# A change to a kernel

A Trainium2 kernel in raw Bass. Each change is traced through the code before it is run; then its result is given, and at the end why.

## The inputs

From the reference program:

~~~python
D_MODEL = 1024
BATCH = 1
SEQ = 256
DEPTH = 2
D_FF = 2816
GDN_HEADS = 8
GDN_DK = 128
GDN_DV = 128
CONV_K = 4
CHUNK = 64
MLA_HEADS = 8
Q_LORA = 384
KV_LORA = 256
QK_NOPE = 128
QK_ROPE = 64
V_HEAD = 128
ROPE_THETA = 10000.0
Q_BLOCK = 128
EPS = 1e-6
N_MOD = 9
GDN_QK = GDN_HEADS * GDN_DK
GDN_V = GDN_HEADS * GDN_DV
GDN_CONV_C = 2 * GDN_QK + GDN_V
MLA_QK = QK_NOPE + QK_ROPE
IN_SIZES = (GDN_CONV_C, GDN_V, GDN_HEADS, GDN_HEADS, Q_LORA, KV_LORA, QK_ROPE, D_MODEL, D_MODEL)
N_IN = GDN_CONV_C + GDN_V + 2 * GDN_HEADS + Q_LORA + KV_LORA + QK_ROPE + 2 * D_MODEL
MEM_LEN = 256
RMS_EPS = 1e-6
NEG_INF = -1e30
FOX_HEAD_DIM = 64
FOX_HEADS = (D_MODEL // 2) // FOX_HEAD_DIM
DIFF_QK_DIM = 64
DIFF_V_DIM = 2 * DIFF_QK_DIM
DIFF_HEADS = (D_MODEL // 2) // DIFF_V_DIM
ATTN_IN_WIDTH = 3 * FOX_HEADS * FOX_HEAD_DIM + FOX_HEADS + DIFF_HEADS * (4 * DIFF_QK_DIM + DIFF_V_DIM)
MLSTM_HEADS = 4
MLSTM_V_DIM = D_MODEL // MLSTM_HEADS
MLSTM_QK_DIM = MLSTM_V_DIM // 2
def setup_inputs(seed=0):
    out = dict(first_inputs(seed))
    for name, value in second_inputs(seed + 1).items():
        if name != "x":
            out[name + "_2"] = value
    return out
def setup_inputs(seed=0):
    import zlib
    import numpy as np
    out = dict(_drawn_inputs(seed))
    spreads = {}
    factors = {'mla_q_lat_gain': 7.07,
     'mla_kv_lat_gain': 3.098,
     'mla_q_norm': 7.186,
     'mla_k_norm': 7.267,
     'mix_norm_2': 4.035,
     'xattn_norm_2': 8.0,
     'mem_norm_2': 8.0,
     'ffn_norm_2': 4.45,
     'diff_lq2_2': 4.779,
     'diff_lk2_2': 8.0,
     'diff_subln_2': 7.915,
     'mlstm_b_i_2': 8.0,
     'mlstm_head_norm_2': 8.0,
     'ffn_conv_b_2': 4.237,
     'final_norm_2': 2.812}
    for name, (base, spread) in spreads.items():
        noise = np.random.default_rng([zlib.crc32(name.encode()), seed]).standard_normal(out[name].shape)
        drawn = base * np.exp(spread * noise) if base else spread * noise
        out[name] = __import__('jax').numpy.asarray(drawn.astype(out[name].dtype))
    for name, factor in factors.items():
        out[name] = (out[name] * factor).astype(out[name].dtype)
    return out
~~~

## The kernel

This version passes the check below. Parts that the changes do not touch are left out, as marked.

~~~python
from contextlib import ExitStack
import math
import numpy as np
import concourse.bass as bass
from concourse import mybir
F32 = mybir.dt.float32
I32 = mybir.dt.int32
ALU = mybir.AluOpType
ACT = mybir.ActivationFunctionType
AXX = mybir.AxisListType.X
P = 128
T = 256
# ... lines 13 to 16 left out
NF = DFF // P
# ... lines 18 to 59 left out
_C2 = dict(mix=8, xattn=8, mem=8, ffn=8, cw=3 * 44, cb=44)
# ... lines 61 to 83 left out
EVENTS = ("slab_used", "bank_free", "products_for_dve", "products_for_act", "operands_of_dve", "operands_of_act",
          "inputs_for_act", "functions_for_dve", "squares_summed", "norm_summed")
class Count:
    def __init__(self):
        self.seen = {n: 0 for n in EVENTS}
    def value(self, name, more=0):
        return self.seen[name] + more
    def next(self, name, n=1):
        self.seen[name] += n
        return self.seen[name]
def build(nc, wstream, astream, crow, xT, memT, pos, par1, par2, pars, const, outT):
    ctx = ExitStack()
    with ctx:
# ... lines 97 to 122 left out
        psum = ctx.enter_context(nc.psum_tensor("psum", [P, 8, 512], F32))
# ... lines 124 to 136 left out
        def S(name, j=0):
# ... lines 138 to 217 left out
        def bank(b, n=1, w=512):
            return psum[:, b:b + n, 0:w]
        slab_used = sem("slab_used")
        bank_free = sem("bank_free")
        products_for_dve = sem("products_for_dve")
# ... lines 223 to 225 left out
        operands_of_act = sem("operands_of_act")
# ... lines 227 to 250 left out
        rows_free = sem("rows_free")
        rows_in = sem("rows_in")
        inputs_in = sem("inputs_in")
        mem_in = sem("mem_in")
        y_out = sem("y_out")
        fills_ready = sem("fills_ready")
        arena_free = sem("arena_free")
        result_ready = sem("result_ready")
        def col(at, b, n=1):
            return small[:, at + b:at + b + n]
        def heads_plan(kind):
            u = []
            if kind == "mla":
                for i in range(MH):
                    u.append(dict(maps=[([qn[:, i], qg[:, i // 2]], [kn[:, i], krs[:, i]])],
                                  v=[[vm[:, t, i * P:(i + 1) * P]] for t in range(2)], out=[qn[:, i]],
                                  causal=True, kind=kind, start=True, stop=True))
            if kind == "fox":
                for i in range(FH):
                    u.append(dict(maps=[([qa[:, i // 2]], [kz[:, i]])],
                                  v=[[va[:, t, i]] for t in range(2)], out=[h[:, i // 2]] if i % 2 else [],
                                  causal=True, kind=kind, start=i % 2 == 0, stop=i % 2 == 1))
            if kind == "diff":
                for i in range(DH):
                    u.append(dict(maps=[([qa[:, 4 + i]], [kz[:, 8 + 2 * i]]),
                                        ([qa[:, 4 + i]], [kz[:, 9 + 2 * i]])],
                                  v=[[vd[:, t, i]] for t in range(2)], out=[h[:, 4 + i]],
                                  causal=True, kind=kind, start=True, stop=True))
            if kind == "mlstm":
                for i in range(LH):
                    u.append(dict(maps=[([qa[:, i]], [qa[:, 4 + i]])],
                                  v=[[xv[:, t, i * 256 + j * P:i * 256 + (j + 1) * P] for j in range(2)]
                                     for t in range(2)], out=[h[:, 2 * i], h[:, 2 * i + 1]],
                                  causal=True, kind=kind, start=True, stop=True))
            if kind == "mem":
                for i in range(XH):
                    u.append(dict(maps=[([xq[:, 2 * i], xq[:, 2 * i + 1]], [xk[:, 2 * i], xk[:, 2 * i + 1]])],
                                  v=[[xvm[:, t, i * 256 + j * P:i * 256 + (j + 1) * P] for j in range(2)]
                                     for t in range(2)], out=[h[:, 2 * i], h[:, 2 * i + 1]],
                                  causal=False, kind=kind, start=True, stop=True))
# ... lines 291 to 296 stand in the diff
            if kind == "diff":
                return 6 if j < DH - 1 else 7
            return 6 + j % 2
        def memory_bank(kind, job):
            return 7 if kind == "diff" or job == 0 else 1 + 2 * (job % 2)
        first_down = [layer * SLABS_1 + n for layer in range(DEPTH) for n in (22, SLABS_1 - 11)]
        first_down += [DEPTH * SLABS_1 + (layer + 1) * (SLABS_2 // 2) - 11 for layer in range(DEPTH)]
        quarter_sums = dict(M1=(0, 0), M2=(0, 2), M6=(0, 1), M5=(2, 0), M7=(2, 1), M3=(1, 0), M4=(3, 0))
        up_banks = dict(M1=(0, 0), M2=(0, 2), M6=(0, 1), M5=(1, 1), M7=(1, 2), M3=(1, 0), M4=(0, 3))
        quick_up = [SLABS_1, 2 * SLABS_1 - 33]
        block = ctx.enter_context(nc.Block())
        @block.sync
        def _(sp):
            sp.dma_start(condb[:], crow.broadcast_to((P, D))).then_inc(cond_in, 16)
            for b in range(HEAD):
                if b == 1:
                    sp.dma_start(x[:], xT).then_inc(norm_inputs_in, 16)
                    sp.dma_start(ones, const[:, 0:P]).then_inc(norm_inputs_in, 16)
                if b == HEAD // 2:
                    sp.dma_start(p1[:], par1.rearrange("l p n -> p l n")).then_inc(gains_in, 16)
                sp.dma_start(ada_head[b], astream[b]).then_inc(head_landed[b], 16)
            b = HEAD + AHEAD
            for i in range(SLABS):
                if i == 1:
                    for dst, src in ((kst[:, P:], const[:, P:]), (posi, pos.broadcast_to((P, T))), (psm[:], pars),
                                     (p2[:], par2.rearrange("l p n -> p l n"))):
                        sp.dma_start(dst, src).then_inc(inputs_in, 16)
                if i == 2:
                    for a in range(HEAD, HEAD + AHEAD):
                        sp.dma_start(aring[:, a % AHEAD], astream[a]).then_inc(ada_landed[a % AHEAD], 16)
                while b < DEPTH * ADA and TURN[b - AHEAD] + RING <= i:
                    sp.wait_ge(ada_used, b - AHEAD + 1)
                    sp.dma_start(aring[:, b % AHEAD], astream[b]).then_inc(ada_landed[b % AHEAD], 16)
                    b += 1
                if i >= RING:
                    sp.wait_ge(slab_used, i - RING + 1)
                sp.dma_start(ring[:, i % RING], wstream[i]).then_inc(landed[i % RING], 16)
            for a in range(2):
                sp.wait_ge(result_ready, a + 1)
                sp.dma_start(outT[:, 4 * a:4 * a + 4], h[:, 4 * a:4 * a + 4]).then_inc(y_out, 16)
# ... lines 337 to 369 left out
        def _(pe):
# ... lines 371 to 376 left out
            def fresh():
                pe.wait_ge(bank_free, cnt.value("bank_free"))
            def linear(nt, kt, rhs, event=None, tps=TPS, burst=False, after={}):
                fresh()
# ... lines 381 to 383 left out
                for n in range(nt):
                    if n % 2 == 0:
                        if job >= 3 and not burst:
                            pe.wait_ge(bank_free, cnt.value("bank_free", job - 2))
# ... lines 388 to 404 left out
                cnt.seen["bank_free"] += job
            def first_slab(v, where):
                slot = at[0] % RING
                slab_wait(at[0])
                pe.wait_ge(bank_free, cnt.value("bank_free", -1))
# ... lines 410 to 420 left out
            def pairs(rhs, event, after=None, first=None):
                if first is not None:
                    first_slab(first, lambda n, k: n * KD + k)
                cnt.seen[event] += KD
                begin = 0 if first is None else 1
                for s in range(begin, NF):
                    slot = at[0] % RING
                    slab_wait(at[0])
                    if s >= 3:
                        pe.wait_ge(bank_free, cnt.value("bank_free", s - 2))
                    elif s == begin:
                        fresh()
                    for n in range(2):
                        for k in range(KD):
                            if s == begin and n == 0:
                                pe.wait_ge(sems[event], cnt.value(event, k + 1 - KD))
# ... lines 437 to 443 left out
                cnt.seen["bank_free"] += NF
            def quick_pairs(rhs, event):
                rounds = quick_up.index(at[0])
                first_slab(bare, lambda n, k: 8 * n + 4 * (k % 2) + k // 2)
                cnt.seen[event] += KD
                for s in range(1, NF):
# ... lines 450 to 452 left out
                    if s >= 4:
                        pe.wait_ge(bank_free, cnt.value("bank_free", s - 3))
                    elif s == 1:
                        fresh()
                    elif s == 2:
                        pe.wait_ge(bank_free, cnt.value("bank_free", 1))
                    if s == 1:
                        for n in range(2):
                            for m in range(4):
                                for a in range(2):
                                    if n == 0:
                                        pe.wait_ge(sems[event], cnt.value(event, 2 * m + a + 1 - KD))
# ... lines 465 to 487 left out
                cnt.seen["bank_free"] += NF
            def tokens_out(nslab, lhs):
                fresh()
                for j in range(nslab):
                    slab_wait(at[0])
                    if j >= 3:
                        pe.wait_ge(bank_free, cnt.value("bank_free", j - 2))
# ... lines 495 to 502 left out
                cnt.seen["bank_free"] += nslab
            def down():
                first = at[0]
                rounds = first_down.index(first)
                units = [(p, m) for p in range(KD // 2) for m in range(NF // 2)]
                for j in range(11):
# ... lines 509 to 511 left out
                    if j == 0:
                        pe.wait_ge(weights_summed, 34 * rounds + 1)
                        pe.wait_ge(bank_free, cnt.value("bank_free", -2))
                    if j == 2:
                        fresh()
                        pe.wait_ge(weights_summed, 34 * rounds + 7)
                    mine = units[4 * j:4 * j + 4]
                    for p in sorted({p for p, m in mine}):
                        b = 4 - 4 * (p % 2)
                        if p >= 2 and mine[0][0] < p or p >= 2 and mine[0][1] == 0:
                            pe.wait_ge(bank_free, cnt.value("bank_free", p - 1))
                        for name, (bk, c) in quarter_sums.items():
# ... lines 524 to 527 left out
                            for u, (q, m) in enumerate(mine):
# ... lines 529 to 541 left out
                                if m == NF // 2 - 1 and name in ("M6", "M7", "M3", "M4"):
                                    mm.then_inc(products_for_dve, 1)
# ... lines 544 to 550 left out
                cnt.seen["bank_free"] += KD // 2
# ... lines 552 to 566 left out
            def token_roots():
# ... lines 568 to 570 left out
                mm.then_inc(products_for_dve, 1)
# ... lines 572 to 595 left out
            def sum_heads(n512, src, first=0):
                for b in range(n512):
                    mm = pe.matmul(psum[:, first + b], lhsT=ones, rhs=src[:, 2 * b:2 * b + 2].rearrange("p a t -> p (a t)"),
                                   start=True, stop=True)
                mm.then_inc(products_for_act, 1)
            def halved():
                first = at[0]
                done = [0]
                at[0] += 2
                def early(tiles):
                    for f in range(done[0], done[0] + tiles):
                        slab, n, k = f // TPS, f // 4, f % 4
                        if f % TPS == 0:
                            slab_wait(first + slab)
                        mm = pe.matmul(psum[:, n // 2, n % 2 * T:(n % 2 + 1) * T],
                                       lhsT=tile_at((first + slab) % RING, f % TPS), rhs=h[:, k],
                                       start=k == 0 and n % 2 == 0, stop=False, skip_group_check=True)
                        if f % TPS == TPS - 1:
                            mm.then_inc(slab_used, 1)
                    done[0] += tiles
                def late():
                    assert done[0] == 2 * TPS
                    pe.wait_ge(operands_of_dve, cnt.next("operands_of_dve"))
                    for f in range(2 * TPS):
                        n, k = f // 4, 4 + f % 4
                        if f % TPS == 0:
                            slab_wait(at[0])
                        mm = pe.matmul(psum[:, n // 2, n % 2 * T:(n % 2 + 1) * T],
                                       lhsT=tile_at(at[0] % RING, f % TPS), rhs=h[:, k], start=False,
                                       stop=k == KD - 1, skip_group_check=True)
                        if f % TPS == 7:
                            mm.then_inc(products_for_dve, 1)
                        if f % TPS == TPS - 1:
                            mm.then_inc(slab_used, 1)
                            at[0] += 1
                    cnt.seen["bank_free"] += 4
                return early, late
            def attention(kind, fill=None, tiles=(), ahead={}, behind={}):
                units = heads_plan(kind)
                n = len(units)
# ... lines 636 to 647 stand in the diff
                    if fill:
                        fill(kind, tiles[i])
                    if 0 <= i - 1 < n:
                        u = units[i - 1]
                        pe.wait_ge(operands_of_dve, cnt.next("operands_of_dve"))
                        for t in range(2):
                            for k in range(2):
                                if u["causal"] and k > t:
                                    continue
                                mm = pe.transpose(psum[:, 4 + (i - 1) % 2, k * T + t * P:k * T + (t + 1) * P],
                                                  LB[:, (i - 1) % 2, 0, t, k * P:(k + 1) * P], ident)
                        mm.then_inc(products_for_act, 1)
                    if 0 <= i - 2 < n:
                        u = units[i - 2]
                        j = i - 2
                        pe.wait_ge(operands_of_act, cnt.next("operands_of_act"))
                        for d in range(len(u["v"][0])):
                            bk = value_bank(kind, j)
                            out = psum[:, bk, d * T:(d + 1) * T]
                            pe.matmul(out, lhsT=u["v"][0][d], rhs=PT[:, j % 2, 0], start=u["start"],
                                      stop=False, skip_group_check=True)
                            c = P if u["causal"] else 0
                            mm = pe.matmul(out[:, c:T], lhsT=u["v"][1][d], rhs=PT[:, j % 2, 1, c:T],
                                           start=False, stop=u["stop"], skip_group_check=True)
                        if u["out"]:
                            mm.then_inc(products_for_dve, 1)
                    if i in behind:
                        behind[i]()
                if kind != "diff":
                    pe.wait_ge(operands_of_dve, cnt.next("operands_of_dve"))
            def rows(src, nh, width):
                for i in range(nh):
                    a = i * width
                    mm = pe.matmul(psum[:, a // 512, a % 512:a % 512 + width],
                                   lhsT=ident[:, i:i + 1].broadcast_to((P, P)), rhs=src, start=True,
                                   stop=True)
                return mm
            def mixer_filler(layer):
                done = [0]
                base = 16 * layer
# ... lines 688 to 728 left out
            def decay_columns():
# ... lines 730 to 732 left out
                mm.then_inc(products_for_dve, 1)
# ... lines 734 to 736 left out
            def keys_by_keys(g):
# ... lines 738 to 742 left out
                mm.then_inc(products_for_dve, 1)
            def inverse(g, fill):
# ... lines 745 to 747 left out
                mm.then_inc(products_for_dve, 1)
# ... lines 749 to 753 left out
                mm.then_inc(products_for_dve, 1)
# ... lines 755 to 760 left out
                for s in range(1, 7):
# ... lines 762 to 767 left out
                    for a in range(2):
# ... lines 769 to 771 left out
                        if s < 6:
                            four(2, a, TTI, XB).then_inc(products_for_dve, 1)
                    for a in range(2):
                        four(4, a, XB, TTI).then_inc(products_for_dve, 1)
            def delta_rule(layer, fill):
                fill("keys")
                pe.wait_ge(operands_of_dve, cnt.next("operands_of_dve"))
                fresh()
# ... lines 780 to 782 left out
                for g in range(2):
# ... lines 784 to 801 left out
                    mm.then_inc(products_for_dve, 1)
# ... lines 803 to 807 left out
                    mm.then_inc(products_for_dve, 1)
# ... lines 809 to 813 left out
                    mm.then_inc(products_for_dve, 1)
# ... lines 815 to 819 left out
                    mm.then_inc(products_for_dve, 1)
# ... lines 821 to 828 left out
                    mm.then_inc(products_for_dve, 1)
            def mla(layer, fill):
                fill("out")
                head_sums()
                fill("out_root")
                pe.wait_ge(roots_read, 4 * layer + 3)
                linear(8, 2, lambda k: lat[:, 3 + k], burst=True)
                fill("key_squares")
                fresh()
                pe.wait_ge(operands_of_dve, cnt.next("operands_of_dve"))
                sum_heads(4, ksq)
                pe.matmul(psum[:, 4, 0:T], lhsT=rot, rhs=kr, start=True, stop=True).then_inc(products_for_dve, 1)
                fill("key_root")
                at[0] += 2
                pe.wait_ge(roots_read, 4 * layer + 4)
                linear(12, 3, lambda k: lat[:, k], tps=12)
                fresh()
                slab_wait(at[0])
                for j in range(4):
                    t, c = j // 2, j % 2
                    for k in range(2):
                        mm = pe.matmul(psum[:, j], lhsT=lat[:, 3 + k, t * P:(t + 1) * P],
                                       rhs=ring[:, at[0] % RING, k * 1024 + c * 512:k * 1024 + (c + 1) * 512],
                                       start=k == 0, stop=k == 1)
                mm.then_inc(slab_used, 1)
                at[0] += 1
                cnt.seen["bank_free"] += 4
                pe.wait_ge(operands_of_dve, cnt.next("operands_of_dve"))
                for i in range(4):
                    mm = pe.matmul(psum[:, 4 + i // 2, i % 2 * T:(i % 2 + 1) * T], lhsT=rot, rhs=qg[:, i], start=True,
                                   stop=True)
                mm.then_inc(products_for_dve, 1)
                fill("rotation")
                fresh()
                pe.wait_ge(operands_of_dve, cnt.next("operands_of_dve"))
                for t in range(2):
                    for i in range(MH):
                        mm = pe.matmul(psum[:, 3, 8 * t + i:8 * t + i + 1], lhsT=sq[:, i, t * P:(t + 1) * P],
                                       rhs=ones[:, 0:1], start=True, stop=True)
                mm.then_inc(products_for_act, 1)
                fill("query_root")
                at[0] += 1
                pe.wait_ge(operands_of_dve, cnt.next("operands_of_dve"))
# ... lines 872 to 878 stand in the diff
                down()
            pe.wait_ge(norm_inputs_in, 32)
            pe.wait_ge(fills_ready, 1)
            for layer in range(DEPTH):
                if layer == 0:
                    norm_all(KD)
                    pairs(lambda k: h[:, k], "operands_of_act")
                else:
                    quick_pairs(lambda k: h[:, k], "operands_of_act")
                down()
                first_slab(bare, lambda n, k: n * KD + k)
                freed[layer] = cnt.value("bank_free")
                linear(22, KD, lambda k: h[:, k], event="operands_of_act",
                       after={9: latent_norms, 11: decay_columns, 17: lambda: head_sums(4)})
                fill = mixer_filler(layer)
                at[0] += 13
                delta_rule(layer, fill)
                mla(layer, fill)
                linear(8, KD, lambda k: qn[:, k])
                linear(8, KD, lambda k: gates[:, 8 + k])
                if layer == 0:
                    pairs(lambda k: h[:, k], "operands_of_act", first=bare)
                else:
                    quick_pairs(lambda k: h[:, k], "operands_of_act")
                down()
            assert at[0] == DEPTH * SLABS_1, at[0]
            linear(17, KD, lambda k: h[:, k], event="operands_of_dve", after={1: norm, 9: norm_memory})
            token_roots()
            tokens_out(4, lambda k: h[:, k])
            fresh()
            pe.wait_ge(operands_of_dve, cnt.next("operands_of_dve"))
            for t in range(2):
                pe.transpose(psum[:, 5, t * P:(t + 1) * P], fr[:, 0, t * P:(t + 1) * P], ident)
            rows(fr[:, 0], FH, T).then_inc(products_for_dve, 1)
            fill = memory_filler()
            fill("fox", FILL_START["fox"])
            pe.wait_ge(operands_of_dve, cnt.next("operands_of_dve"))
            attention("fox", fill, FILL_FOX)
            early, late = halved()
# ... lines 918 to 928 left out
            fresh()
# ... lines 930 to 932 left out
            rows(fr[:, 0], LH, T).then_inc(products_for_dve, 1)
# ... lines 934 to 951 left out
        def _(act):
# ... lines 953 to 979 left out
            def memory_gain(layer):
                a = C2["mem"][0]
# ... lines 982 to 1017 left out
            def swiglu_gate(first=False):
# ... lines 1019 to 1023 left out
                cnt.seen["slab_used"] += 11
            def quick_swiglu_gate():
# ... lines 1026 to 1033 left out
                cnt.seen["slab_used"] += NF - 2 + 11
            def mixer(layer):
# ... lines 1036 to 1106 left out
                            E(XB[:, 4 * a:4 * a + 4].rearrange("p a t -> p (a t)"), psum[:, a], ACT.Identity
                              ).then_inc(operands_of_act, 1)
                        if f"level{g}{s}" in MIX_FILL:
                            move(f"level{g}{s}")
                        if g == 0 and s in (2, 3):
                            silu(8 + s)
                    act.wait_ge(products_for_act, cnt.next("products_for_act"))
                    E(vtok.rearrange("p (b a) t -> p b (a t)", a=4), psum[:, 0:2, :], ACT.Identity)
                    E(ktok.rearrange("p a t -> p (a t)"), psum[:, 2], ACT.Identity).then_inc(functions_for_dve, 1)
                    for point in ("rb", "u0", "state", "carry", "u1"):
                        move(f"{point}{g}")
                move("out")
                roots(4, 1.0 / P, sq4b)
                move("out_root")
                act.wait_ge(inputs_for_act, cnt.next("inputs_for_act", 2))
                E(ksq, kn, ACT.Square).then_inc(functions_for_dve, 1)
                move("key_squares")
                roots(4, 1.0 / 192, rs8b, ksq.rearrange("p (b a) t -> p b (a t)", a=2))
                move("key_root")
                act.wait_ge(inputs_for_act, cnt.next("inputs_for_act"))
                E(sq[:], qn, ACT.Square).then_inc(functions_for_dve, 1)
                move("rotation")
                log_and_exp()
                act.wait_ge(products_for_act, cnt.next("products_for_act"))
                E(small[:, RQ:RQ + 16], psum[:, 3, 0:16], ACT.Ln, bias=epsc[:, 0:1], scale=1.0 / 192
                  ).then_inc(functions_for_dve, 1)
                act.drain()
                E(small[:, RQ:RQ + 16], small[:, RQ:RQ + 16], ACT.Exp, scale=-0.5).then_inc(functions_for_dve, 1)
                move("query_root")
                attention("mla")
                cnt.seen["slab_used"] = base + 78
            def attention(kind, evacuate=None, tiles=()):
                units = heads_plan(kind)
                n = len(units)
                for i in range(n + 2):
                    if i < n:
                        b = i % 2
                        act.wait_ge(inputs_for_act, cnt.next("inputs_for_act"))
                        for m in range(len(units[i]["maps"])):
# ... lines 1146 to 1152 stand in the diff
                                            dict(accum_out=col(SM, b * 4 + m * 2 + t))))
                        if kind == "mlstm":
                            last = E(col(EM, b * 2, 2), col(EM, b * 2, 2), ACT.Exp)
                        last.then_inc(functions_for_dve, 1)
                    if evacuate:
                        evacuate(kind, tiles[i])
                    if 0 <= i - 1 < n:
                        act.wait_ge(products_for_act, cnt.next("products_for_act"))
                        bp = (i - 1) % 2
                        if units[i - 1]["causal"]:
                            E(PT[:, bp, 0], psum[:, 4 + bp, 0:T], ACT.Identity)
                            E(PT[:, bp, 1, P:T], psum[:, 4 + bp, T + P:2 * T], ACT.Identity
                              ).then_inc(operands_of_act, 1)
                        else:
                            E(PT[:, bp].rearrange("p a t -> p (a t)"), psum[:, 4 + bp], ACT.Identity
                              ).then_inc(operands_of_act, 1)
            def softplus_tail(v, w):
                act.wait_ge(inputs_for_act, cnt.next("inputs_for_act"))
                E(w, v, ACT.Abs)
                act.drain()
                E(w, w, ACT.Exp, scale=-1.0)
                act.drain()
                E(w, w, ACT.Ln, bias=1.0).then_inc(functions_for_dve, 1)
            def conv_silu(n):
                for s in range(n):
                    act.wait_ge(inputs_for_act, cnt.next("inputs_for_act"))
                    E(qkv[:, 2 * s:2 * s + 2], qkv[:, 2 * s:2 * s + 2], ACT.Silu
                      ).then_inc(functions_for_dve, 1)
            def gelu_gates(layer):
                a = C2["cb"][0]
                for s in range(NF):
                    act.wait_ge(inputs_for_act, cnt.next("inputs_for_act"))
                    E(gate4[:, 0], gate4[:, 0], ACT.Gelu_apprx_tanh, bias=p2[:, layer, a + s:a + s + 1]
                      ).then_inc(functions_for_dve, 1)
            def cross(layer):
                norm(KD, squared=True)
                attention("mem")
                norm(KD, squared=True)
                gelu_gates(layer)
# ... lines 1192 to 1238 left out
        def _(dve):
# ... lines 1240 to 1264 left out
            def norm(src, kt, gain, dst, shifted=True):
                root_of_mean(kt * P)
                for k in range(kt):
                    STT(out=dst[:, k], in0=src[:, k], scalar=gain(k), in1=std[:], op0=ALU.mult,
# ... lines 1269 to 1281 left out
            def token_roots():
                D().then_inc(operands_of_dve, 1)
                dve.wait_ge(products_for_dve, cnt.next("products_for_dve"))
                V.tensor_copy(col(RT, 0, 2), psum[:, 5, 0:P + 1:P])
                D()
            def jobs(nt, kt, tps=TPS, per=2):
                for j in range((nt + per - 1) // per):
                    n = min(per, nt - per * j)
                    last = (per * j + n) * kt - 1
                    dve.wait_ge(slab_used, cnt.value("slab_used", last // tps + 1))
                    yield per * j, n, psum[:, j % 4, 0:n * T].rearrange("p (a t) -> p a t", a=n)
                cnt.seen["slab_used"] += (nt * kt + tps - 1) // tps
# ... lines 1294 to 1296 left out
            def halves():
                for j in range(4):
                    if j % 2 == 0:
                        dve.wait_ge(products_for_dve, cnt.next("products_for_dve"))
                    else:
                        dve.wait_ge(slab_used, cnt.value("slab_used", 3 + j // 2))
                    yield 2 * j, 2, psum[:, j].rearrange("p (a t) -> p a t", a=2)
                cnt.seen["slab_used"] += 4
# ... lines 1305 to 1328 left out
            def token_sums(src, dst, m, n):
                v = src[:, 2 * m:2 * m + 2 * n].rearrange("p (m j) (l t) -> p m j l t", j=2, l=2)
# ... lines 1331 to 1408 left out
            def down(gcol, turn=None, scaled_to=None, gain=None):
                def product():
                    dve.wait_ge(products_for_dve, cnt.next("products_for_dve"))
# ... lines 1412 to 1416 left out
                first = cnt.value("slab_used")
# ... lines 1418 to 1446 left out
                cnt.seen["slab_used"] += 11
# ... lines 1448 to 1490 left out
                TT(mods[:, lo:hi], sums[:, layer * ADA + lo:layer * ADA + hi], p1[:, layer, a + lo:a + hi], ALU.add)
                D()
                a = C1[("norm_ffn1", "norm_mix", "norm_ffn2")[n]][0]
                STT(out=mulc[:, 8 * n:8 * n + 8], in0=mods[:, lo + 8:lo + 16], scalar=1.0,
                    in1=p1[:, layer, a:a + 8], op0=ALU.add, op1=ALU.mult)
                D()
            def gains(layer, n):
                D()
                a = C1["ada_b"][0]
                lo, hi = 24 * n + 16, 24 * n + 24
                TT(mods[:, lo:hi], sums[:, layer * ADA + lo:layer * ADA + hi], p1[:, layer, a + lo:a + hi], ALU.add)
                D()
                TS(mulc[:, 24 + 8 * n:32 + 8 * n], mods[:, lo:hi], 1.0, 1.0 if n == 1 else 0.5, ALU.add, ALU.mult)
                D()
            def conv_taps(dst, src, taps):
                nt = len(taps)
                first = 4 - nt
                for a in range(2):
                    TS(dst[a], src[:, a, first:first + T], taps[0](a), None, ALU.mult)
                for j in range(1, nt):
                    D()
                    for a in range(2):
                        last = STT(out=dst[a], in0=src[:, a, first + j:first + j + T], scalar=taps[j](a),
                                   in1=dst[a], op0=ALU.mult, op1=ALU.add)
                return last
            def conv_layer(n, tap, dst, turn=None, root=None):
                for n0, _, b in jobs(2 * n, KD):
                    if root is None:
                        V.tensor_copy(cbuf[:, :, 3:3 + T], b).then_inc(bank_free, 1)
                    else:
                        TT(cbuf[:, :, 3:3 + T], b, both(root), ALU.mult).then_inc(bank_free, 1)
                    D()
                    conv_taps([dst[:, n0], dst[:, n0 + 1]], cbuf,
                                               [lambda a, j=j: tap(j, n0 + a) for j in range(4)]).then_inc(inputs_for_act, 1)
                    D()
                    if turn is not None:
                        ada_sums(turn + n0 // 2)
            def attention(kind, scale, evacuate=None, tiles=()):
                units = heads_plan(kind)
                n = len(units)
# ... lines 1531 to 1539 stand in the diff
                            continue
                        mask = (K("bmask") if kind == "diff" else K("cmask")).rearrange("p (a t) -> p a t", a=2)
                        for t in range(2):
                            w = width(kind, t)
                            d, k, z = dst[:, t, 0:w], mask[:, t, 0:w], s[:, t, 0:w]
                            if kind == "mlstm":
                                TT(d, k, sq[:, i, 0:w], ALU.add)
                            elif kind == "mla":
                                STT(out=d, in0=z, scalar=col(RQ, 8 * t + i), in1=k, op0=ALU.mult, op1=ALU.add)
                            else:
                                STT(out=d, in0=z, scalar=scale, in1=k, op0=ALU.mult, op1=ALU.add)
                        D()
                        if kind == "fox":
                            for t in range(2):
                                w = width(kind, t)
                                TT(dst[:, t, 0:w], dst[:, t, 0:w], sq[:, i, 0:w], ALU.subtract)
                            D()
                        for t in range(2):
                            V.tensor_reduce(col(MX, b * 4 + 2 * m + t, 1), dst[:, t, 0:width(kind, t)], AXX, ALU.max)
                    D()
                    w = 2 * nm
                    mx, nmx = col(MX, b * 4, w), col(NM, b * 4, w)
                    if kind == "fox":
                        f = small[:, FC + i:FC + i + 9:8]
                        TT(mx, mx, f, ALU.add)
                        D()
                        TT(nmx, f, mx, ALU.subtract).then_inc(inputs_for_act, 1)
                    elif kind == "mlstm":
                        TS(nmx, mx, 0.0, -1.0, ALU.max, ALU.mult)
                        D()
                        f = small[:, FC + i:FC + i + 9:8]
                        TT(col(EM, b * 2, 2), nmx, f, ALU.subtract).then_inc(inputs_for_act, 1)
                    else:
                        TS(nmx, mx, -(scale if kind == "mem" else 1.0), None, ALU.mult).then_inc(inputs_for_act, 1)
                def normalise(i):
                    b = i % 2
                    nm = len(units[i]["maps"])
                    dve.wait_ge(functions_for_dve, cnt.next("functions_for_dve"))
                    sm, rc = col(SM, b * 4, 2 * nm), col(RC, b * 4, 2 * nm)
                    if kind == "mlstm":
                        for t in range(2):
                            w = width(kind, t)
                            STT(out=LB[:, b, 0, t, 0:w], in0=psum[:, b * 2, t * T:t * T + w], scalar=scale,
                                in1=LB[:, b, 0, t, 0:w], op0=ALU.mult, op1=ALU.mult, accum_out=col(SM, b * 4 + t))
                        D()
                        TS(rc, sm, -1.0, None, ALU.mult)
                        D()
                        TT(rc, rc, sm, ALU.max)
                        D()
                        TT(rc, rc, col(EM, b * 2, 2), ALU.max)
                        D()
                        V.reciprocal(rc, rc)
                    else:
                        V.reciprocal(rc, sm)
                    D()
                    if kind == "diff":
                        TS(col(RC, b * 4 + 2, 2), col(RC, b * 4 + 2, 2), col(LAM, 2), None, ALU.mult)
                        D()
                        for t in range(2):
                            v = LB[:, b, 1, t, 0:width(kind, t)]
                            TS(v, v, col(RC, b * 4 + 2 + t), None, ALU.mult)
                        D()
                    for t in range(2):
                        r = col(RC, b * 4 + t)
                        w = width(kind, t)
                        v = LB[:, b, 0, t, 0:w]
                        if kind == "diff":
                            last = STT(out=v, in0=v, scalar=r, in1=LB[:, b, 1, t, 0:w], op0=ALU.mult, op1=ALU.subtract)
                        else:
                            last = TS(v, v, r, None, ALU.mult)
                    last.then_inc(operands_of_dve, 1)
                for i in range(n + 2):
                    if i < n:
                        stage(i)
# ... lines 1614 to 1626 stand in the diff
                return STT(out=dst, in0=src, scalar=scalar, in1=r, op0=ALU.mult, op1=ALU.mult)
            def branch_evacuator(layer):
                first, done = layer * SLABS_1 + 66, [0]
                def evacuate(tiles):
                    before = done[0] // TPS
                    done[0] += tiles
                    for job in range(before, done[0] // TPS):
                        v = gates[:, 2 * job:2 * job + 2]
                        dve.wait_ge(slab_used, first + job + 1)
                        dve.wait_ge(fill_moved, 16 * layer + 8 + job + 1)
                        TT(v, v, psum[:, 1 + 2 * (job % 2)].rearrange("p (a t) -> p a t", a=2), ALU.mult
                           ).then_inc(branch_moved, 1)
                return evacuate
            def convolve(layer, c):
                n = (8, 0, 16)[c // 4] + 2 * (c % 4)
                if c < 8:
                    dve.wait_ge(bank_free, freed[layer] + 3 + c + 1)
                else:
                    dve.wait_ge(fill_moved, 16 * layer + c - 8 + 1)
                conv_taps([qkv[:, n], qkv[:, n + 1]], raw[:, c % RAWS],
                          [lambda a, j=j: C("conv", 24 * j + n + a) for j in range(4)]).then_inc(conv_done, 1)
                D()
            def head_squares(layer, c, t):
                dve.wait_ge(silu_done, 12 * layer + c)
                v = qkv[:, t:t + 8]
                TT(sq[:], v, v, ALU.mult).then_inc(operands_of_dve, 1)
            def head_scale(t, s):
                inverse_root(sq[:], ms8, rs8)
                v = qkv[:, t:t + 8]
                STT(out=v, in0=v, scalar=s, in1=sq[:], op0=ALU.mult, op1=ALU.mult)
                D()
            def mixer_inputs(layer):
                base = layer * SLABS_1
                V.memset(raw[:, :, :, 0:3], 0.0)
                ada_sums(base + 34)
                dve.wait_ge(functions_for_dve, cnt.next("functions_for_dve"))
                TT(sql, lat[:, 0:5], lat[:, 0:5], ALU.mult).then_inc(squares_summed, 1)
                TS(ba[:, 1], ba[:, 1], 0.0, None, ALU.max)
                D()
# ... lines 1666 to 1693 left out
                dve.wait_ge(products_for_dve, cnt.next("products_for_dve"))
# ... lines 1695 to 1708 left out
            def delta_rule(layer):
# ... lines 1710 to 1717 left out
                def product():
                    dve.wait_ge(products_for_dve, cnt.next("products_for_dve"))
# ... lines 1720 to 1797 left out
            def mla(layer):
# ... lines 1799 to 1816 left out
                dve.wait_ge(products_for_dve, cnt.next("products_for_dve"))
# ... lines 1818 to 1821 left out
                cnt.seen["slab_used"] = base + 61
# ... lines 1823 to 1849 left out
                dve.wait_ge(products_for_dve, cnt.next("products_for_dve"))
# ... lines 1851 to 1862 left out
                cnt.seen["slab_used"] = base + 70
                dve.wait_ge(fill_moved, 16 * layer + 16)
            def cross(layer):
# ... lines 1866 to 1868 left out
                attention("mem", XSCALE)
# ... lines 1870 to 2028 left out
            dve.wait_ge(products_for_dve, cnt.next("products_for_dve"))
# ... lines 2030 to 2042 left out
            cnt.seen["slab_used"] += 8
# ... lines 2044 to 2074 left out
            dve.wait_ge(products_for_dve, cnt.next("products_for_dve"))
# ... lines 2076 to 2090 left out
            cnt.seen["slab_used"] += 8
# ... lines 2092 to 2119 left out
def quarter_slabs(w):
    t = weight_tiles(w)
    n, k = t.shape[:2]
    units = t.reshape(n // 2, 2, k // 2, 2, P, P).transpose(0, 2, 1, 3, 4, 5).reshape(-1, 4, P, P)
    return slabs_of(units.reshape(-1, 4, 4, P, P).swapaxes(1, 2))
# ... lines 2125 to 2246 left out
~~~

## The check

Each version is built for the chip and then run in the instruction-level simulator with its race detector on. The run must end, and the outputs must be finite and agree with the reference within bounds. A version can fail by a data race, a semaphore race, a deadlock, NaN or inf, wrong values, a read of memory that it has not written, or a refusal by the build. The simulator fills memory that was never written with NaN and refuses most reads of bytes that still belong to an earlier tile.

## Change 1, to the kernel above

~~~diff
--- before.py
+++ after.py
@@ -291,6 +291,8 @@
             return u
         def width(kind, t):
             return T if kind == "mem" or t else P
+        def score_bank(kind, i):
+            return i if kind == "mem" else i % 2 * 2
         def value_bank(kind, j):
             if kind == "fox":
                 return 6 + j // 2 % 2
@@ -636,12 +638,14 @@
                 for i in range(n + 2):
                     if i in ahead:
                         ahead[i]()
-                    if i < n:
-                        for m, (qs, ks) in enumerate(units[i]["maps"]):
+                    for s in range(n) if kind == "mem" and i == 0 else (i,) if kind != "mem" and i < n else ():
+                        if kind == "mem":
+                            pe.wait_ge(bank_free, cnt.value("bank_free", s + 1 - n))
+                        for m, (qs, ks) in enumerate(units[s]["maps"]):
                             for t in range(2):
                                 for a in range(len(qs)):
                                     w = width(kind, t)
-                                    mm = pe.matmul(psum[:, i % 2 * 2 + m, t * T:t * T + w],
+                                    mm = pe.matmul(psum[:, score_bank(kind, s) + m, t * T:t * T + w],
                                                    lhsT=qs[a][:, t * P:(t + 1) * P], rhs=ks[a][:, 0:w],
                                                    start=a == 0, stop=a == len(qs) - 1)
                         mm.then_inc(products_for_dve, 1)
@@ -872,7 +876,6 @@
                 attention("mla", branch_filler(layer), FILL_BRANCH)
             def cross(layer):
                 linear(8, KD, lambda k: h2[:, k], event="operands_of_dve", after={1: norm})
-                fresh()
                 attention("mem")
                 linear(8, KD, lambda k: h[:, k])
                 pairs(lambda k: h2[:, k], "operands_of_dve", after=norm)
@@ -1146,7 +1149,7 @@
                             for t in range(2):
                                 dst = src = LB[:, b, m, t, 0:width(kind, t)]
                                 if kind == "mem":
-                                    src = psum[:, b * 2, t * T:(t + 1) * T]
+                                    src = psum[:, i, t * T:(t + 1) * T]
                                 last = E(dst, src, ACT.Exp, bias=col(NM, b * 4 + m * 2 + t),
                                          scale=XSCALE if kind == "mem" else 1.0,
                                          **({} if kind == "mlstm" else
@@ -1531,9 +1534,10 @@
                 def stage(i):
                     b = i % 2
                     nm = len(units[i]["maps"])
-                    dve.wait_ge(products_for_dve, cnt.next("products_for_dve"))
+                    dve.wait_ge(products_for_dve, cnt.value("products_for_dve", i + 1) if kind == "mem" else
+                                cnt.next("products_for_dve"))
                     for m in range(nm):
-                        s = psum[:, b * 2 + m].rearrange("p (a t) -> p a t", a=2)
+                        s = psum[:, score_bank(kind, i) + m].rearrange("p (a t) -> p a t", a=2)
                         dst = LB[:, b, m]
                         if kind == "mem":
                             V.tensor_reduce(col(MX, b * 4, 2), s, AXX, ALU.max)
@@ -1614,13 +1618,16 @@
                     if 0 <= i - 1 < n:
                         normalise(i - 1)
                     if 0 <= i - 2 < n and units[i - 2]["out"]:
-                        dve.wait_ge(products_for_dve, cnt.next("products_for_dve"))
                         j = i - 2
+                        dve.wait_ge(products_for_dve, cnt.value("products_for_dve", n + j + 1) if kind == "mem" else
+                                    cnt.next("products_for_dve"))
                         bk = value_bank(kind, j)
                         for d, dst in enumerate(units[j]["out"]):
                             last = V.tensor_copy(dst, psum[:, bk, d * T:(d + 1) * T])
                     if evacuate:
                         evacuate(tiles[i])
+                if kind == "mem":
+                    cnt.seen["products_for_dve"] += 2 * n
                 if kind != "diff":
                     last.then_inc(operands_of_dve, 1)
             def scaled(dst, src, scalar, r):
~~~

### Trace

1. The hunks in order.
 - `score_bank` is new: bank `i` for "mem", `i % 2 * 2` otherwise.
 - PE attention: for "mem" all scores are issued in iteration 0, each behind a `bank_free` wait. Other kinds keep one unit per iteration.
 - PE `cross`: `fresh()` before `attention("mem")` is removed.
 - ACT: the exponential of "mem" reads `psum[:, i]` instead of `psum[:, b * 2]`.
 - DVE `stage`: a new wait value on `products_for_dve`, and the source bank comes from `score_bank`.
 - DVE output copy: wait value `n + j + 1` for "mem", and after the loop `cnt.seen["products_for_dve"] += 2 * n`.

2. Size of the case. "mem" units use `xq[:, 2 * i]`, `xq[:, 2 * i + 1]` and fill `h[:, 2 * i]`, `h[:, 2 * i + 1]`. D is 1024, so there are 8 tiles and n = 4. Score banks are 0, 1, 2, 3 with m = 0 only. Each matmul writes `t * T:t * T + 256`, so two halves fill 512 fp32, one bank. Transposes use 4 and 5. `value_bank` for "mem" falls to `6 + j % 2`, banks 6 and 7. No region overlaps another.

3. For the other kinds, `score_bank` returns 0 or 2, plus m, as before, and `(i,)` gives one pass with s = i. `mm.then_inc(products_for_dve, 1)` sits inside the `for s` loop, so "mem" makes four increments up front, one per unit. For "mem" with i > 0 the tuple is empty and `mm` is assigned again in the transposes before its next use.

4. Does the removed `fresh()` leave a bank or `xq` unguarded? The preceding `linear(8, KD, ...)` has four jobs and ends with `cnt.seen["bank_free"] += job`, that is 4. DVE's `jobs` reads job j from `psum[:, j % 4]`. The new waits are `cnt.value("bank_free", s + 1 - n)`: s = 0 gives base − 3 (job 0 freed), s = 1 gives base − 2, s = 2 gives base − 1, s = 3 gives base. Bank s is exactly the bank of job s, and head s reads tiles 2s and 2s + 1, the two tiles of job s. By s = 3 the wait equals the removed `fresh()`, so everything after the scores is as ordered as before. The evacuation line itself is left out; the old guard on `xq` was also `bank_free` alone. It would need the last write of each job to carry the increment, which the bank release counts by job suggest.

5. Can DVE reading one bank meet PE writing it? While PE writes scores of head 0 in bank 0, DVE may still evacuate job 1 from bank 1. The Trainium skill's PSUM page makes a collision a matter of the same bank and quadrant; these banks differ. Score s is written only after job s left its bank, and `stage(s)` reads it only after score s was counted.

6. Counts on `products_for_dve`. PE order of increments: scores 1, 2, 3, 4, then outputs 5, 6, 7, 8. `stage(i)` waits base + i + 1: 1, 2, 3, 4. Output j waits base + 4 + j + 1: 5, 6, 7, 8. DVE order is stage 0; stage 1; stage 2 with output 0 (5); stage 3 with output 1 (6); outputs 2 and 3 (7, 8). Nothing else within advances `cnt` for this name: `normalise` takes `functions_for_dve`. The end adds 2n = 8, matching PE. All increments come from PE matmuls, which the TensorE page says complete in program order, so no threshold is met by the wrong one.

7. Does issuing scores early remove an order that protected `LB`? Formerly score 2 came after transposes of unit 0, so `stage(2)` implied those reads had ended. That implication is now gone. ACT writes `LB[:, 0]` again in the exponential of unit 2, at i = 2. ACT at i = 1, however, executes `act.wait_ge(products_for_act, ...)` for the transposes of unit 0 and copies them to `PT` before reaching i = 2. The increment is on the last transpose of unit 0. Exponential 3 against transposes 1 closes the same way at i = 2.

8. `NM` and `SM` have two slots. `stage(2)` rewrites `NM` slot 0, which exponential 0 read as bias. DVE runs `normalise(0)` in iteration 1, after waiting on `functions_for_dve` from exponential 0, so the read has ended. Exponential 2 rewrites `SM` slot 0 only after `stage(2)` signals `inputs_for_act`, and that follows `normalise(0)`, which read `SM`; drains lie between.

9. `PT` slot 0 is rewritten by ACT at i = 3, after `products_for_act` for transposes 2. On PE, value matmuls of unit 0 are in iteration 2 and transposes 2 in iteration 3, so the former finish first. Bank 4 is rewritten by transposes 2 only after PE waited `operands_of_act` for unit 0 in iteration 2. Bank 6 is rewritten by values 2 in iteration 4; PE has by then waited for `normalise(3)`, which DVE reaches in iteration 4, after copy 0 in iteration 2.

10. ACT's `psum[:, i]`: the enclosing loop variable is the unit and the branch lies under `if i < n`, so i is 0 to 3, agreeing with `score_bank`. DVE's `tensor_reduce` on the same bank precedes the increment ACT waits on, with a `D()` between, so no two engines read the bank together. PE does not write score banks again until the next `linear`, which follows the final `operands_of_dve` wait; that increment follows `normalise(3)` and hence exponential 3.

11. Deadlock: score waits need only DVE's evacuations of the previous linear, which come before DVE's attention and need nothing from the scores. Later waits form the old chain.

12. Weighing. The riskiest new access is ACT's write of `LB[:, 0]` for unit 2, which lost its order through the scores; the `products_for_act` wait in ACT's iteration 1 closes it. Bank waits and counts agree by number. The remaining doubt is the unseen evacuation of `xq`. The forecast is that the version passes.

Verdict before the run: it passes the check (chance of passing: 90 in 100).

### Result

The version passed the check. It also gave the right result on a Trainium2 chip.

## Why change 1 passed

A near version failed with a data race:

~~~text
PsumBankConflict: PSUM bank conflict (core 0): PE WRITE(psum) and the earlier DVE READ(psum) both use PSUM bank 6, partitions 0-31, and nothing orders them: the earlier instruction is DVE instruction #2146 and engine PE is only synchronized with DVE instructions through #2144.
Prior Instruction I-16209 : DVE TensorCopy out=[dt.float32@h_set+256:[[2048, 128], [1, 256]]] in=[dt.float32@psum_set+3328:[[4096, 128], [1, 256]]] 
[cut]
~~~

From that version to this one:

~~~diff
--- before.py
+++ after.py
@@ -1535,5 +1535,6 @@
                     b = i % 2
                     nm = len(units[i]["maps"])
-                    dve.wait_ge(products_for_dve, cnt.next("products_for_dve"))
+                    dve.wait_ge(products_for_dve, cnt.value("products_for_dve", i + 1) if kind == "mem" else
+                                cnt.next("products_for_dve"))
                     for m in range(nm):
                         s = psum[:, score_bank(kind, i) + m].rearrange("p (a t) -> p a t", a=2)
@@ -1618,6 +1619,7 @@
                         normalise(i - 1)
                     if 0 <= i - 2 < n and units[i - 2]["out"]:
-                        dve.wait_ge(products_for_dve, cnt.next("products_for_dve"))
                         j = i - 2
+                        dve.wait_ge(products_for_dve, cnt.value("products_for_dve", n + j + 1) if kind == "mem" else
+                                    cnt.next("products_for_dve"))
                         bk = value_bank(kind, j)
                         for d, dst in enumerate(units[j]["out"]):
@@ -1625,4 +1627,6 @@
                     if evacuate:
                         evacuate(tiles[i])
+                if kind == "mem":
+                    cnt.seen["products_for_dve"] += 2 * n
                 if kind != "diff":
                     last.then_inc(operands_of_dve, 1)
~~~

The easiest place to break was the count on `products_for_dve`. PE now raises it for scores 1, 2, 3, 4 before any output, then 5, 6, 7, 8, while DVE still takes output 0 between stages 2 and 3. The copy holds because it waits for `n + j + 1`: 5 for output 0, which only the value matmuls of unit 0 can reach. `stage` waits for `i + 1`, and `+= 2 * n` restores the count.

In the near version both places used `cnt.next`. Stages 0 to 2 took 1, 2, 3, so output 0 took 4, which the fourth score already meets. Its copy could then run before PE wrote bank 6. The message fits: the read at `psum_set+3328` is bank 6, column 256, and `h_set+256` is `h[:, 1]`, so it is output 0 with d = 1.

The PE write is likely unit 0's value matmul. PE had waited for `normalise(1)`, likely ending at #2144, and the two copies follow it. Unit 2's write comes after later waits.

The deciding rule, from the code and the message, is that a wait must name at least the count its own producer reaches; the PSUM page adds that same bank and quadrant conflicts.

The trace in hindsight. The forecast was right. Step 6 decided it: recounted, PE gives 1 to 4 for scores and 5 to 8 for outputs, and DVE waits for 1, 2, 3 and 5, then 4 and 6, then 7 and 8. Steps 4, 7, 8 and 9 recount correctly: waits of base − 3 to base, `LB` closed by ACT's `products_for_act` wait, bank 6 by `normalise(3)`. Step 4 rested on the left-out evacuation of `xq`, and step 2 took n = 4 from the width of `h`. The result settles the doubt about `xq` for the checker's run, and the chip gave the right result too.

To carry over. When a producer's increments on one shared semaphore are moved ahead of others, recount every consumer wait in the producer's new order, since a running counter in the consumer's program order can be met by a different increment.
